# A change to a kernel

A Trainium2 kernel in raw Bass. Each change is traced through the code before it is run; then its result is given, and at the end why.

## The inputs

From the reference program:

~~~python
D_MODEL = 1024
BATCH = 1
SEQ = 2048
DEPTH = 1
MIX_WIDTH = D_MODEL
GROUP_WIDTH = MIX_WIDTH // 4
ATTN_HEADS = 4
ATTN_QK_DIM = GROUP_WIDTH // ATTN_HEADS // 2
ATTN_V_DIM = 2 * ATTN_QK_DIM
Q_BLOCK = 128
CONF_KERNEL = 31
SHORT_KERNEL = 3
POOL_WINDOWS = (2, 4, 8, 16)
POOL_GROUPS = len(POOL_WINDOWS)
POOL_GROUP_DIM = GROUP_WIDTH // POOL_GROUPS
D_FF = 4 * D_MODEL
EPS = 1e-6
N_MOD = 6
A_QK = ATTN_HEADS * 2 * ATTN_QK_DIM
A_V = ATTN_HEADS * ATTN_V_DIM
B_IN = 2 * GROUP_WIDTH
C_IN = 3 * GROUP_WIDTH
D_IN = GROUP_WIDTH
IN_WIDTH = 2 * A_QK + A_V + B_IN + C_IN + D_IN
IN_SPLITS = (A_QK, 2 * A_QK, 2 * A_QK + A_V, 2 * A_QK + A_V + B_IN, 2 * A_QK + A_V + B_IN + C_IN)
kernel_name = 'hybrid_parallel_headgroup_adaln_trunk'
_drawn_inputs = setup_inputs
def setup_inputs(seed: int = 0) -> dict:
    key = jax.random.key(seed)
    ks = jax.random.split(key, 24)
    f32 = jnp.float32
    nrm = lambda k, shape, sd: jax.random.normal(k, shape, f32) * sd
    L = DEPTH
    return {
        'x': nrm(ks[0], (BATCH, SEQ, D_MODEL), 1.0),
        'c': nrm(ks[1], (BATCH, D_MODEL), 1.0),
        'w_ada': nrm(ks[2], (L, D_MODEL, N_MOD * D_MODEL), D_MODEL ** -0.5),
        'b_ada': nrm(ks[3], (L, N_MOD * D_MODEL), 0.02),
        'norm1_g': 1.0 + nrm(ks[4], (L, D_MODEL), 0.02),
        'norm2_g': 1.0 + nrm(ks[5], (L, D_MODEL), 0.02),
        'w_in': nrm(ks[6], (L, D_MODEL, IN_WIDTH), D_MODEL ** -0.5),
        'w_out': nrm(ks[7], (L, MIX_WIDTH, D_MODEL), MIX_WIDTH ** -0.5),
        'q_norm_g': 1.0 + nrm(ks[8], (L, ATTN_QK_DIM), 0.02),
        'k_norm_g': 1.0 + nrm(ks[9], (L, ATTN_QK_DIM), 0.02),
        'lam_params': nrm(ks[10], (L, 4, ATTN_QK_DIM), 0.1),
        'attn_sub_g': 1.0 + nrm(ks[11], (L, ATTN_V_DIM), 0.02),
        'conf_dw_w': nrm(ks[12], (L, CONF_KERNEL, GROUP_WIDTH), CONF_KERNEL ** -0.5),
        'conf_dw_b': nrm(ks[13], (L, GROUP_WIDTH), 0.02),
        'conf_ln_g': 1.0 + nrm(ks[14], (L, GROUP_WIDTH), 0.02),
        'conf_ln_b': nrm(ks[15], (L, GROUP_WIDTH), 0.02),
        'short_conv_w': nrm(ks[16], (L, SHORT_KERNEL, GROUP_WIDTH), SHORT_KERNEL ** -0.5),
        'pool_w': nrm(ks[17], (L, POOL_GROUPS, POOL_GROUP_DIM, POOL_GROUP_DIM), POOL_GROUP_DIM ** -0.5),
        'pool_scale': 1.0 + nrm(ks[18], (L, GROUP_WIDTH), 0.1),
        'w_ff1': nrm(ks[19], (L, D_MODEL, D_FF), D_MODEL ** -0.5),
        'w_ff2': nrm(ks[20], (L, D_FF, D_MODEL), D_FF ** -0.5),
    }
def setup_inputs(seed=0):
    import zlib
    import numpy as np
    out = dict(_drawn_inputs(seed))
    spreads = {}
    factors = {'norm1_g': 3.268,
     'norm2_g': 14.17,
     'q_norm_g': 23.894,
     'k_norm_g': 22.683,
     'lam_params': 8.0,
     'attn_sub_g': 64.0,
     'conf_dw_b': 64.0,
     'conf_ln_g': 64.0,
     'conf_ln_b': 64.0,
     'pool_scale': 8.0}
    for name, (base, spread) in spreads.items():
        noise = np.random.default_rng([zlib.crc32(name.encode()), seed]).standard_normal(out[name].shape)
        drawn = base * np.exp(spread * noise) if base else spread * noise
        out[name] = __import__('jax').numpy.asarray(drawn.astype(out[name].dtype))
    for name, factor in factors.items():
        out[name] = (out[name] * factor).astype(out[name].dtype)
    return out
~~~

## The kernel

This version passes the check below. Parts that the changes do not touch are left out, as marked.

~~~python
from contextlib import ExitStack
import concourse.bass as bass
from concourse import mybir
F32 = mybir.dt.float32
F32R = mybir.dt.float32r
ALU = mybir.AluOpType
ACT = mybir.ActivationFunctionType
AX = mybir.AxisListType
P = 128
SEQ = 2048
D = 1024
DC = D // P
NT = SEQ // P
HALF = SEQ // 2
HT = HALF // P
BLK = 512
NB = HALF // BLK
GW = 256
GC = GW // P
D_FF = 4 * D
HEADS, QKD, VD = 4, 32, 64
MAPS = 2 * HEADS
# ... lines 23 to 25 left out
TAPS = 31
STAPS = 3
# ... lines 28 to 34 stand in the diff
KC_OUT = 4
FG = D_FF // GW
C_ITEMS = KC_OUT + 2 * FG
BROADCASTS = 10
R_C, R_B, R_N1, R_N2 = 0, 8, 56, 64
R_DWB, R_LNG, R_LNB, R_PSC, R_END1 = 72, 74, 76, 78, 80
# ... lines 41 to 54 stand in the diff
    out = [("stack", u // HEADS + 1, u % HEADS)] if u // HEADS + 1 < NT else []
    return out + [("att", j, f) for j in range(NT // 4) for f in range(GC) if u == 16 * j + 21 + f]
FILLS = [("stack", 0, f) for f in range(4)] + [x for u in range(STEPS) for x in fills_of(u)]
FILL_NO = {x: n for n, x in enumerate(FILLS)}
# ... lines 59 to 75 left out
def trunk(nc, x, c, w_ada, b_ada, norm1_g, norm2_g, w_in, w_out, q_norm_g, k_norm_g, lam_params,
# ... lines 77 to 79 left out
    with ctx:
        KB = 1024
        base = 16512
        def sb(name, kb, shape, dt=F32):
            return nc.alloc_sbuf_tensor_at("sb_" + name, shape, dt, offset=base + int(kb * KB))
# ... lines 85 to 91 left out
        ones_mean = sb("ones_mean", 1.5, [P, P])
        pool_blk = sb("pool_blk", 2, [P, GC, P])
        col1 = sb("col1", 3, [P, R_END1])
        col2 = sb("col2", 3.375, [P, R_END2])
# ... lines 96 to 99 left out
        silu_c = sb("silu_c", 5.125, [P, DC])
        gain1 = sb("gain1", 5.1875, [P, DC])
        shift1 = sb("shift1", 5.25, [P, DC])
        gain2 = sb("gain2", 5.3125, [P, DC])
        shift2 = sb("shift2", 5.375, [P, DC])
# ... lines 105 to 108 left out
        diag_sum = sb("diag_sum", 5.8125, [P, 2 * DC])
        eps_col, lam_neg = small[:, 0:1], small[:, 1:2]
        gate_row = sb("gate_row", 6, [P, 2, D])
# ... lines 112 to 116 left out
        gated = sb("gated", 126, [P, GC, HALF])
        acc = sb("acc", 134, [P, GC, HALF])
        at = 150
        x_in = [sb(f"x_in{s}", at + 4 * s, [P, D]) for s in range(2)]
        h_tmp = sb("h_tmp", 158, [P, DC, P])
        conf = sb("conf", 162, [P, GC, TAPS - 1 + HALF])
# ... lines 123 to 131 stand in the diff
        win_b = sb("win_b", 189.5, [P, POOL_HALO + BLK])
        ada = sb("ada", 191.75, [P, 2 * D])
        qk_sq = sb("qk_sq", 199.75, [P, BLK])
        qkv_out = [sb(f"qkv_out{s}", 201.75 + 2 * s, [P, BLK]) for s in range(2)]
# ... lines 136 to 162 left out
        psum = ctx.enter_context(nc.psum_tensor("ps", [P, 8, BLK], F32))
        ps_t = psum[:, 0:2, :].rearrange("p a b -> p (a b)").rearrange("p (k t) -> p k t", t=P)
        tab_ld, bc_ld, dve_chain, act_chain, pool_chain = [sem(n) for n in (
            "tab_ld", "bc_ld", "dve_chain", "act_chain", "pool_chain")]
# ... lines 167 to 170 left out
        ada_ld, ada_used = sem("ada_ld"), sem("ada_used")
# ... lines 172 to 179 left out
        proj_ready = sem("proj_ready")
        qsq_ready, qss_ready, qrms_ready, qn_ready = [sem(n) for n in (
            "qsq_ready", "qss_ready", "qrms_ready", "qn_ready")]
        qkv_ready, qkv_st = sem("qkv_ready"), [sem(f"qkv_st{s}") for s in range(2)]
        v_ready, gated_ready, conf_ready, conv_ready, prod_ready, short_ready = [sem(n) for n in (
            "v_ready", "gated_ready", "conf_ready", "conv_ready", "prod_ready", "short_ready")]
        lnd_ready, lnsq_ready, lnsd_ready, lnz_ready, lny_ready, lnsig_ready, lnout_ready = [sem(n) for n in (
            "lnd_ready", "lnsq_ready", "lnsd_ready", "lnz_ready", "lny_ready", "lnsig_ready", "lnout_ready")]
        ud_ready, win_ready, pool_y, halo_saved, poolout_ready = [sem(n) for n in (
            "ud_ready", "win_ready", "pool_y", "halo_saved", "poolout_ready")]
        stage_st, ln_st, mod2_ready = [sem("stage_st0"), sem("stage_st1")], sem("ln_st"), sem("mod2_ready")
# ... lines 191 to 204 left out
            "ff1_mm", "relu_ready", "sq_ready", "uhi_ready", "u_ready")]
        ff2_mm, ff2_read, out_st = [sem(n) for n in ("ff2_mm", "ff2_read", "out_st")]
# ... lines 207 to 213 stand in the diff
            kind, h, a, b = OUTS[o]
            if kind == "qk":
# ... lines 216 to 234 left out
        def used(w):
            h, i = divmod(w, NI)
            if i < 3:
                last = ("v", h, HT - 2, 0) if i == 2 else ("qk", h, HT - 1, 0)
            else:
# ... lines 240 to 248 stand in the diff
            return v_turn(h, t) % 2
        def stores_before_qk(n):
            return qk_turn(n) // 2
        def stores_before_v(h, t):
            return v_turn(h, t) // 2
        def stores_of_stage(n, short):
            return (2 * NB * GC * (n // (NB * GC)) + NB * GC * short + n % (NB * GC)) // 2
# ... lines 256 to 279 left out
        def _(sp):
# ... lines 281 to 300 left out
            def load_w_in(w):
                if w:
                    raw_free(w)
                c0 = ITEMS[w % NI][1]
                sp.dma_start(by_k8(w_raw[:, :]), w_in_v[:, :, c0:c0 + GW]).then_inc(w_ld, 16)
# ... lines 306 to 319 left out
            def load_ada(h, k):
                if h * DC + k:
                    sp.wait_ge(ada_used, h * DC + k)
                gate0, norm0 = (2 + 3 * h) * D, (3 + h) * D
                sp.dma_start(ada[:, 0:D], w_ada_v[:, k, gate0:gate0 + D]).then_inc(ada_ld, 16)
                sp.dma_start(ada[:, D:2 * D], w_ada_v[:, k, norm0:norm0 + D]).then_inc(ada_ld, 16)
            def store_qk(n):
                sp.wait_ge(qk_ready, n + 1)
                s = slot_of_qk(n)
                sp.dma_start(qkv_v[:, n, 0:2 * GW], qkv_out[s][:, :]).then_inc(qkv_st[s], 16)
            def store_v(h, t):
                s = slot_of_v(h, t)
                sp.wait_ge(v_ready, h * HT // 2 + t // 2 + 1)
                sp.dma_start(qkv_v[:, h * HT + t:h * HT + t + 2, 2 * GW:3 * GW],
                             qkv_out[s][:, :].rearrange("p (t d) -> p t d", t=2)).then_inc(qkv_st[s], 16)
            def store_mixer(h, chunk, ready):
                for b in range(NB):
                    for cc in range(GC):
                        n = chan_no(h, cc, b)
                        t0 = h * HALF + b * BLK
                        sp.wait_ge(ready, n + 1)
                        sp.dma_start(mix_v[:, chunk + cc, t0:t0 + BLK], stage[n % 2][:, :]).then_inc(stage_st[n % 2], 16)
# ... lines 342 to 381 stand in the diff
                sp.wait_ge(qkv_st[s], 16 * (NT + NT // 2) // 2)
                sp.wait_ge(stage_st[s], 16 * 4 * NB * GC // 2)
            sp.wait_ge(proj_ready, len(OUTS))
            sp.wait_ge(mod2_ready, 2)
            sp.wait_ge(h_ready, NT)
# ... lines 387 to 463 left out
        def _(pool):
            links = [0]
            def link(ins):
                links[0] += 1
                ins.then_inc(pool_chain, 1)
                pool.wait_ge(pool_chain, links[0])
# ... lines 470 to 487 left out
            def windows(n, cc):
# ... lines 489 to 494 left out
                last = pool.tensor_tensor(out=win_b[:, 3:end], in0=win_a[:, 3:end], in1=win_a[:, 1:end - 2], op=ALU.add)
                if cc:
                    link(last)
                    link(pool.tensor_tensor(out=win_a[:, 7:end], in0=win_b[:, 7:end], in1=win_b[:, 3:end - 4], op=ALU.add))
                    last = pool.tensor_tensor(out=win_b[:, 15:end], in0=win_a[:, 15:end], in1=win_a[:, 7:end - 8], op=ALU.add)
                last.then_inc(win_ready, 1)
            def ln_out(h):
                for b in range(NB):
# ... lines 503 to 509 stand in the diff
                if h:
                    ln_out(0)
                for b in range(NB):
# ... lines 513 to 515 left out
            def split_tail(n, a):
                pool.wait_ge(split_hi, 2 * n + a + 1)
                hi, lo = heads_tails(a)
                src = qk_in[n % 2][:, a, :].rearrange("p (m o d) -> p m o d", o=1, d=QKD).to_broadcast([P, MAPS, 2, QKD])
# ... lines 520 to 531 left out
        def _(act):
# ... lines 533 to 538 left out
            def w_in_head(w):
                w_head(w, w % 3, (w_ld, 16 * (w + 1)), used(w - 3) if w >= 3 else None)
# ... lines 541 to 544 left out
            def modulate(n, tmp, gain, shift):
                act.wait_ge(xt_ready, n + 1)
                if n:
                    act.wait_ge(h_ready, n)
                for k in range(DC):
                    last = A(tmp[:, k, :], ps_t[:, k, :], ACT.Identity, scale=gain[:, k:k + 1], bias=shift[:, k:k + 1])
                last.then_inc(hmod_ready, 1)
            def h_head(n, tmp):
                act.wait_ge(hmod_ready, n + 1)
                t = n % HT
                A(h_hi[:, :, t * P:(t + 1) * P], tmp[:, :, :], ACT.Copy).then_inc(hhi_ready, 1)
# ... lines 556 to 573 left out
            def qk_square(n):
                o = OUT_NO["qk", n // HT, n % HT, 0]
                act.wait_ge(proj_ready, o + 1)
                if n:
                    act.wait_ge(qss_ready, n)
                A(qk_sq[:, :], bank(o), ACT.Square).then_inc(qsq_ready, 1)
                act.wait_ge(qss_ready, n + 1)
# ... lines 581 to 603 stand in the diff
                        o = OUT_NO[kind, h, cc, b]
                        act.wait_ge(proj_ready, o + 1)
                        evacuate(o, cc, b, chan_no(h, cc, b))
            def to_ud(o, cc, b, n):
                if n >= GC:
                    act.wait_ge(halo_saved, n - GC + 1)
                A(ud[:, cc, POOL_HALO:], bank(o), ACT.Copy).then_inc(ud_ready, 1)
            def to_gated(func):
                def evacuate(o, cc, b, n):
                    A(gated[:, cc, b * BLK:(b + 1) * BLK], bank(o), func).then_inc(gated_ready, 1)
                return evacuate
            def to_pool_stage(o, cc, b, n):
# ... lines 616 to 662 stand in the diff
                if a == 0:
                    act.wait_ge(qk_ld[n % 2], 16 * (n // 2 + 1))
                if n:
                    act.wait_ge(x_fill, FILL_NO["stack", n - 1, 2 * a + 1] + 1)
                src = qk_in[n % 2][:, a, :].rearrange("p (m o d) -> p m o d", o=1, d=QKD).to_broadcast([P, MAPS, 2, QKD])
                A(hi, src, ACT.Copy).then_inc(split_hi, 1)
            def read_fill(x):
                kind, i, f = FILLS[x]
                act.wait_ge(x_fill, x + 1)
                if kind == "stack":
                    m0, src = 4 * (f % 2), psum[:, 7, :].rearrange("p (m t) -> p m t", m=4)
                    dst = q_stack[i % 2][:, m0:m0 + 4, :] if f < 2 else k_stack[:, m0:m0 + 4, i * P:(i + 1) * P]
# ... lines 675 to 796 left out
        def _(dve):
            V = nc.vector
            links = [0]
            def mark(ins):
                links[0] += 1
                ins.then_inc(dve_chain, 1)
                return links[0]
            def link(ins):
                dve.wait_ge(dve_chain, mark(ins))
# ... lines 806 to 817 left out
            def h_tail(n, tmp):
                t = n % HT
                dve.wait_ge(hhi_ready, n + 1)
                tok = slice(t * P, (t + 1) * P)
                V.tensor_tensor(out=h_lo[:, :, tok], in0=tmp[:, :, :], in1=f32(h_hi[:, :, tok]),
                                op=ALU.subtract).then_inc(h_ready, 1)
# ... lines 824 to 827 left out
            def w_in_tail(w):
                w_tail(w, w % 3)
# ... lines 830 to 833 left out
            def columns(rows, n, tmp):
                blocks = tmp.rearrange("p (m c) -> p m c", c=P)
                link(V.tensor_tensor(out=blocks, in0=rows.rearrange("p a n -> p (a n)").rearrange("p (m c) -> p m c", c=P),
                                     in1=ident[:, :].rearrange("p (o c) -> p o c", o=1).to_broadcast([P, n, P]), op=ALU.mult))
                link(V.tensor_reduce(out=diag_sum[:, 0:n], in_=blocks, axis=AX.X, op=ALU.add))
# ... lines 839 to 872 left out
            def qk_sums(n):
                dve.wait_ge(qsq_ready, n + 1)
                V.tensor_reduce(out=small[:, 32:48], in_=qk_sq[:, :].rearrange("p (a d) -> p a d", d=QKD),
                                axis=AX.X, op=ALU.add).then_inc(qss_ready, 1)
            def qk_normalise(n):
# ... lines 878 to 880 left out
                if stores_before_qk(n):
                    dve.wait_ge(qkv_st[s], 16 * stores_before_qk(n))
                r = small[:, 64:80].rearrange("p (a o) -> p a o", o=1).to_broadcast([P, 2 * MAPS, QKD])
                V.tensor_tensor(out=qkv_out[s][:, :].rearrange("p (a d) -> p a d", d=QKD),
# ... lines 885 to 922 stand in the diff
                y = pool_in[:, cc, b * BLK:(b + 1) * BLK]
                first = POOL_HALO if h == b == 0 else 0
                for part, win in ((slice(0, 64), win_a), (slice(64, P), win_b)):
# ... lines 926 to 930 left out
                    last = V.scalar_tensor_tensor(out=y[part, first:BLK], in0=win[part, POOL_HALO + first:],
                                                  scalar=inv_win[part, cc:cc + 1], in1=ud[part, cc, POOL_HALO + first:],
                                                  op0=ALU.mult, op1=ALU.subtract)
# ... lines 934 to 940 stand in the diff
                    n = h * HT + t
# ... lines 942 to 1030 stand in the diff
                i, s = u // HEADS, u % 3
                nch = len(sc_chunks(i))
# ... lines 1033 to 1176 left out
        def _(pe):
# ... lines 1178 to 1185 left out
            def transposes(n, src):
                pe.wait_ge(xn_ready, n + 1)
                if n:
                    pe.wait_ge(hmod_ready, n)
                for k in range(DC):
                    ins = nc.tensor.transpose(ps_t[:, k, :], src[:, k * P:(k + 1) * P], ident[:, :])
                ins.then_inc(xt_ready, 1)
# ... lines 1193 to 1195 left out
            nc.tensor.transpose(psum[:, 1, 0:R_END2], table2[:, :], ident[0:R_END2, 0:R_END2]).then_inc(tab_t, 1)
            pe.wait_ge(siluc_ready, 1)
            for k in range(DC):
                pe.wait_ge(ada0_ld[k % 4], 16 * (k // 4 + 1))
                for m in range(4):
                    ins = M(psum[:, 2 + m, :], silu_c[:, k:k + 1].to_broadcast([P, P]), ada_first[k % 4][:, m * BLK:(m + 1) * BLK],
                            start=(k == 0), stop=(k == DC - 1), skip_group_check=True)
                ins.then_inc(ada0_used if k < DC - 1 else mod1_mm, 1)
# ... lines 1204 to 1211 stand in the diff
                return by_k8(part[w % 3][:, :])
            def project_rows(h, t, w, dst):
# ... lines 1214 to 1223 stand in the diff
                        col, tok = slice(cc * P, (cc + 1) * P), slice(b * BLK, (b + 1) * BLK)
                        ins = mm3(bank(o), [(wh[:, k, col], wl[:, k, col], h_hi[:, k, tok], h_lo[:, k, tok])
                                            for k in range(DC)])
                        ins.then_inc(proj_ready, 1)
            def modulation(h, k):
# ... lines 1229 to 1258 stand in the diff
                    free(o)
                    item_ready(w0)
# ... lines 1261 to 1279 stand in the diff
                        free(o)
                        pe.wait_ge(pool_y, chan_no(h, cc, b) + 1)
                        if h == 0 and b == 0 and cc == 0:
# ... lines 1283 to 1294 stand in the diff
            def fill(x):
                kind, i, f = FILLS[x]
                if x:
                    pe.wait_ge(x_read, x)
                if kind == "stack":
                    a = f // 2
                    pe.wait_ge(split_lo, 2 * i + a + 1)
                    src = f32((k_split if a else q_split)[:, :, :, :]).rearrange("p m s d -> p m (s d)")
# ... lines 1303 to 1456 left out
~~~

## The check

Each version is built for the chip and then run in the instruction-level simulator with its race detector on. The run must end, and the outputs must be finite and agree with the reference within bounds. A version can fail by a data race, a semaphore race, a deadlock, NaN or inf, wrong values, a read of memory that it has not written, or a refusal by the build. The simulator fills memory that was never written with NaN and refuses most reads of bytes that still belong to an earlier tile.

## Change 1, to the kernel above

~~~diff
--- before.py
+++ after.py
@@ -28,7 +28,7 @@
 POOL_HALO = 16
 NEG = -1.0e30
 Q0, K0, V0, VAL0, GATE0, BG0, CG0, XC0, UD0 = range(0, 9 * GW, GW)
-ITEMS = [("q", Q0), ("k", K0), ("v", V0), ("ud", UD0), ("gate", GATE0), ("val", VAL0),
+ITEMS = [("q", Q0), ("k", K0), ("v", V0), ("gate", GATE0), ("val", VAL0), ("ud", UD0),
          ("cg", CG0), ("xc", XC0), ("bg", BG0)]
 NI = len(ITEMS)
 ITEM = DC * GW
@@ -41,14 +41,17 @@
 R_DWW, R_SW, R_END2 = 0, 62, 68
 def projections():
     chan = [(b, c) for b in range(NB) for c in range(GC)]
-    ln = lambda h: [("ln", h, b, s) for b in range(NB) for s in (0, 1)]
     out = []
+    def ln(h, b):
+        return [("ln", h, b, s) for s in (0, 1)]
     for h in range(2):
-        out += [("qk", h, t, 0) for t in range(HT)] + [("v", h, t, 0) for t in range(0, HT, 2)]
-        out += ln(0) if h else []
-        for kind in ("ud", "gate", "pool", "val", "cg", "xc", "bg"):
+        for t in range(0, HT, 2):
+            out += [("qk", h, t, 0), ("qk", h, t + 1, 0), ("v", h, t, 0)]
+        for kind in ("gate", "val", "ud", "cg", "pool", "xc", "bg"):
+            if h and kind in ("gate", "val", "bg"):
+                out += {"gate": ln(0, 0), "val": ln(0, 1), "bg": ln(1, 0)}[kind]
             out += [(kind, h, c, b) for b, c in chan]
-    return out + ln(1)
+    return out + ln(1, 1)
 UNITS = NT * HEADS
 STEPS = UNITS + 7
 def fills_of(u):
@@ -123,9 +126,9 @@
         halo2 = sb("halo2", 170.25, [P, GC, 2])
         prod = sb("prod", 170.5, [P, GC, 2 + HALF])
         pool_in = sb("pool_in", 170.5, [P, GC, HALF])
-        ln_sq = sb("ln_sq", 170.5, [P, GC, BLK])
-        ln_sig = sb("ln_sig", 174.5, [P, BLK])
-        ln_rs = sb("ln_rs", 176.5, [P, BLK])
+        ln_sq = [sb(f"ln_sq{h}", k, [P, GC, BLK]) for h, k in enumerate((170.5, 191.75))]
+        ln_sig = [sb(f"ln_sig{h}", k, [P, BLK]) for h, k in enumerate((174.5, 195.75))]
+        ln_rs = [sb(f"ln_rs{h}", k, [P, BLK]) for h, k in enumerate((176.5, 197.75))]
         stage = [sb(f"stage{s}", 179 + 2 * s, [P, BLK]) for s in range(2)]
         ud = sb("ud", 183, [P, GC, POOL_HALO + BLK])
         win_a = sb("win_a", 187.25, [P, POOL_HALO + BLK])
@@ -207,7 +210,7 @@
         OUTS = projections()
         OUT_NO = {o: n for n, o in enumerate(OUTS)}
         def bank(o):
-            return psum[:, 2 + o % 3, :]
+            return psum[:, (2, 3, 4, 7)[o % 4], :]
         def chan_no(h, cc, b):
             return (h * NB + b) * GC + cc
         def released(o):
@@ -240,9 +243,9 @@
                 last = (ITEMS[i][0], h, GC - 1, NB - 1)
             return proj_ready, OUT_NO[last] + 1
         def qk_turn(n):
-            return (n // HT) * (HT + HT // 2) + n % HT
+            return n // 2 * 3 + n % 2
         def v_turn(h, t):
-            return h * (HT + HT // 2) + HT + t // 2
+            return (h * HT + t) // 2 * 3 + 2
         def slot_of_qk(n):
             return qk_turn(n) % 2
         def slot_of_v(h, t):
@@ -342,40 +345,46 @@
             def store_ln(h):
                 sp.wait_ge(lnout_ready, GC * NB * (h + 1))
                 sp.dma_start(mix_v[:, 2:4, h * HALF:(h + 1) * HALF], acc[:, :, :]).then_inc(ln_st, 16)
+            def store_turn(n):
+                store_qk(n)
+                if n % 2:
+                    store_v(n // HT, n % HT - 1)
+            load_w_in(1)
             for h in range(2):
                 w0 = h * NI
                 for t in range(HT):
                     n = h * HT + t
                     if t == 0:
-                        load_w_in(w0 + 1)
-                    if t == 2:
                         load_w_in(w0 + 2)
                     if n + 2 < NT:
                         load_x(n + 2)
-                    if t >= 1:
-                        store_qk(n - 1)
-                load_ada(h, 0)
-                store_qk(h * HT + HT - 1)
-                load_w_in(w0 + 3)
-                for t in range(0, HT, 2):
-                    store_v(h, t)
+                    if t >= 2:
+                        store_turn(n - 2)
+                    if t == 2:
+                        load_w_in(w0 + 3)
+                    if t == 3:
+                        load_ada(h, 0)
+                store_turn(h * HT + HT - 2)
+                load_w_in(w0 + 4)
+                store_turn(h * HT + HT - 1)
                 load_ada(h, 1)
-                load_w_in(w0 + 4)
+                load_w_in(w0 + 5)
+                load_w_in(w0 + 6)
+                load_ada(h, 2)
+                load_ada(h, 3)
                 if h:
                     store_ln(0)
-                load_ada(h, 2)
-                load_w_in(w0 + 5)
-                load_ada(h, 3)
+                load_w_in(w0 + 7)
+                load_ada(h, 4)
+                load_w_in(w0 + 8)
+                load_ada(h, 5)
+                if h == 0:
+                    load_w_in(NI)
+                load_ada(h, 6)
                 store_mixer(h, 6, poolout_ready)
-                load_w_in(w0 + 6)
-                load_ada(h, 4)
-                load_w_in(w0 + 7)
-                load_ada(h, 5)
-                load_w_in(w0 + 8)
-                load_ada(h, 6)
+                load_ada(h, 7)
                 if h == 0:
-                    load_w_in(w0 + NI)
-                load_ada(h, 7)
+                    load_w_in(NI + 1)
                 store_mixer(h, 4, short_ready)
             store_ln(1)
             for s in range(2):
@@ -503,7 +512,7 @@
                     for cc in range(GC):
                         pool.wait_ge(lnsig_ready, chan_no(h, cc, b) + 1)
                         y = acc[:, cc, b * BLK:(b + 1) * BLK]
-                        pool.tensor_tensor(out=y, in0=y, in1=ln_sig[:, :], op=ALU.mult).then_inc(lnout_ready, 1)
+                        pool.tensor_tensor(out=y, in0=y, in1=ln_sig[h][:, :], op=ALU.mult).then_inc(lnout_ready, 1)
             for h in range(2):
                 for t in range(HT):
                     norm_gain(h * HT + t)
@@ -581,23 +590,22 @@
                 if n:
                     act.wait_ge(qn_ready, n)
                 A(small[:, 48:64], small[:, 32:48], ACT.Sqrt, bias=eps_col, scale=1.0 / QKD).then_inc(qrms_ready, 1)
-            def layer_norm(h):
-                for b in range(NB):
-                    m, blk = h * NB + b, slice(b * BLK, (b + 1) * BLK)
-                    act.wait_ge(lnd_ready, m + 1)
-                    A(ln_sq[:, :, :], acc[:, :, blk], ACT.Square).then_inc(lnsq_ready, 1)
-                    o = OUT_NO["ln", h, b, 1]
-                    act.wait_ge(proj_ready, o + 1)
-                    A(ln_rs[:, :], bank(o), ACT.Sqrt, bias=eps_col).then_inc(lnsd_ready, 1)
-                    act.wait_ge(lnz_ready, m + 1)
-                    for cc in range(GC):
-                        y, n = acc[:, cc, blk], GC * m + cc
-                        A(y, y, ACT.Identity, scale=col1[:, R_LNG + cc:R_LNG + cc + 1],
-                          bias=col1[:, R_LNB + cc:R_LNB + cc + 1]).then_inc(lny_ready, 1)
-                        act.wait_ge(lny_ready, n + 1)
-                        if n:
-                            act.wait_ge(lnout_ready, n)
-                        A(ln_sig[:, :], y, ACT.Sigmoid).then_inc(lnsig_ready, 1)
+            def layer_norm(h, b):
+                m, blk = h * NB + b, slice(b * BLK, (b + 1) * BLK)
+                act.wait_ge(lnd_ready, m + 1)
+                A(ln_sq[h][:, :, :], acc[:, :, blk], ACT.Square).then_inc(lnsq_ready, 1)
+                o = OUT_NO["ln", h, b, 1]
+                act.wait_ge(proj_ready, o + 1)
+                A(ln_rs[h][:, :], bank(o), ACT.Sqrt, bias=eps_col).then_inc(lnsd_ready, 1)
+                act.wait_ge(lnz_ready, m + 1)
+                for cc in range(GC):
+                    y, n = acc[:, cc, blk], GC * m + cc
+                    A(y, y, ACT.Identity, scale=col1[:, R_LNG + cc:R_LNG + cc + 1],
+                      bias=col1[:, R_LNB + cc:R_LNB + cc + 1]).then_inc(lny_ready, 1)
+                    act.wait_ge(lny_ready, n + 1)
+                    if n:
+                        act.wait_ge(lnout_ready, n)
+                    A(ln_sig[h][:, :], y, ACT.Sigmoid).then_inc(lnsig_ready, 1)
             def each_block(kind, h, evacuate):
                 for b in range(NB):
                     for cc in range(GC):
@@ -616,47 +624,55 @@
                 if n >= 2:
                     act.wait_ge(stage_st[n % 2], 16 * stores_of_stage(n, False))
                 A(stage[n % 2][:, :], bank(o), ACT.Copy, scale=col1[:, R_PSC + cc:R_PSC + cc + 1]).then_inc(poolout_ready, 1)
+            def copy_v(h, t):
+                o, s = OUT_NO["v", h, t, 0], slot_of_v(h, t)
+                act.wait_ge(proj_ready, o + 1)
+                if stores_before_v(h, t):
+                    act.wait_ge(qkv_st[s], 16 * stores_before_v(h, t))
+                A(qkv_out[s][:, :], bank(o), ACT.Copy).then_inc(v_ready, 1)
             for h in range(2):
                 w0 = h * NI
                 for t in range(HT):
                     n = h * HT + t
+                    if t + 1 < HT:
+                        modulate(n + 1, h_tmp, gain1, shift1)
+                        h_head(n + 1, h_tmp)
                     if n + 2 < NT:
                         rms_root(n + 2)
                     if t:
                         qk_square(n - 1)
-                    if t + 1 < HT:
-                        modulate(n + 1, h_tmp, gain1, shift1)
-                        h_head(n + 1, h_tmp)
-                    if t == 2:
+                    if t >= 2 and t % 2 == 0:
+                        copy_v(h, t - 2)
+                    if t == 0:
                         w_in_head(w0 + 2)
+                w_in_head(w0 + 3)
                 qk_square(h * HT + HT - 1)
-                w_in_head(w0 + 3)
-                for t in range(0, HT, 2):
-                    o, s = OUT_NO["v", h, t, 0], slot_of_v(h, t)
-                    act.wait_ge(proj_ready, o + 1)
-                    act.wait_ge(qkv_st[s], 16 * stores_before_v(h, t))
-                    A(qkv_out[s][:, :], bank(o), ACT.Copy).then_inc(v_ready, 1)
+                copy_v(h, HT - 2)
+                w_in_head(w0 + 4)
                 if h:
-                    layer_norm(0)
-                w_in_head(w0 + 4)
-                each_block("ud", h, to_ud)
+                    layer_norm(0, 0)
                 w_in_head(w0 + 5)
                 if h:
                     act.wait_ge(prod_ready, NB * GC * h)
                 each_block("gate", h, to_gated(ACT.Sigmoid))
+                w_in_head(w0 + 6)
+                if h:
+                    layer_norm(0, 1)
+                w_in_head(w0 + 7)
+                each_block("ud", h, to_ud)
+                w_in_head(w0 + 8)
+                act.wait_ge(conf_ready, NB * GC * (h + 1))
+                each_block("cg", h, to_gated(ACT.Copy))
                 each_block("pool", h, to_pool_stage)
-                w_in_head(w0 + 6)
-                act.wait_ge(conf_ready, NB * GC * (h + 1))
-                w_in_head(w0 + 7)
-                each_block("cg", h, to_gated(ACT.Copy))
-                w_in_head(w0 + 8)
                 if h == 0:
                     w_in_head(NI)
+                    w_in_head(NI + 1)
                     modulate(HT, h_tmp, gain1, shift1)
                     act.wait_ge(*used(NI - 1))
                     h_head(HT, h_tmp)
-                    w_in_head(NI + 1)
-            layer_norm(1)
+                else:
+                    layer_norm(1, 0)
+            layer_norm(1, 1)
             act.wait_ge(proj_ready, len(OUTS))
             def split_head(n, a):
                 hi, lo = heads_tails(a)
@@ -885,38 +901,40 @@
                                 in0=bank(OUT_NO["qk", n // HT, n % HT, 0]).rearrange("p (a d) -> p a d", d=QKD),
                                 in1=r, op=ALU.mult).then_inc(qn_ready, 1)
             def conv_taps(h):
-                marks = []
-                for j in range(TAPS):
-                    for cc in range(GC):
-                        w, src, dst = col2[:, R_DWW + GC * j + cc:R_DWW + GC * j + cc + 1], conf[:, cc, j:j + HALF], acc[:, cc, :]
-                        if j == 0:
-                            if h and cc == 0:
-                                dve.wait_ge(ln_st, 16)
-                            ins = V.tensor_scalar(dst, src, w, col1[:, R_DWB + cc:R_DWB + cc + 1], ALU.mult, ALU.add)
-                        else:
-                            dve.wait_ge(dve_chain, marks[-GC])
-                            ins = V.scalar_tensor_tensor(out=dst, in0=src, scalar=w, in1=dst, op0=ALU.mult, op1=ALU.add)
-                        if j == TAPS - 1 and cc == GC - 1:
-                            ins.then_inc(conv_ready, 1)
-                        else:
-                            marks.append(mark(ins))
-                        yield
-                dve.wait_ge(conv_ready, h + 1)
+                for b in range(NB):
+                    marks = []
+                    dve.wait_ge(conf_ready, NB * GC * h + GC * (b + 1))
+                    for j in range(TAPS):
+                        for cc in range(GC):
+                            w = col2[:, R_DWW + GC * j + cc:R_DWW + GC * j + cc + 1]
+                            src, dst = conf[:, cc, b * BLK + j:b * BLK + j + BLK], acc[:, cc, b * BLK:(b + 1) * BLK]
+                            if j == 0:
+                                if h and b == 0 and cc == 0:
+                                    dve.wait_ge(ln_st, 16)
+                                ins = V.tensor_scalar(dst, src, w, col1[:, R_DWB + cc:R_DWB + cc + 1], ALU.mult, ALU.add)
+                            else:
+                                dve.wait_ge(dve_chain, marks[-GC])
+                                ins = V.scalar_tensor_tensor(out=dst, in0=src, scalar=w, in1=dst, op0=ALU.mult, op1=ALU.add)
+                            if j == TAPS - 1 and cc == GC - 1:
+                                ins.then_inc(conv_ready, 1)
+                            else:
+                                marks.append(mark(ins))
+                            yield
+                dve.wait_ge(conv_ready, NB * (h + 1))
                 link(V.tensor_copy(conf[:, :, 0:TAPS - 1], conf[:, :, HALF:HALF + TAPS - 1]))
             def pump(taps, n):
                 for _ in range(n):
                     next(taps, None)
-            def layer_norm(h):
-                for b in range(NB):
-                    blk = slice(b * BLK, (b + 1) * BLK)
-                    o = OUT_NO["ln", h, b, 0]
-                    dve.wait_ge(proj_ready, o + 1)
-                    V.tensor_tensor(out=acc[:, 0, blk], in0=acc[:, 0, blk], in1=bank(o), op=ALU.subtract)
-                    V.tensor_tensor(out=acc[:, 1, blk], in0=acc[:, 1, blk], in1=bank(o), op=ALU.subtract).then_inc(lnd_ready, 1)
-                    dve.wait_ge(lnsd_ready, h * NB + b + 1)
-                    link(V.reciprocal(ln_rs[:, :], ln_rs[:, :]))
-                    V.tensor_tensor(out=acc[:, 0, blk], in0=acc[:, 0, blk], in1=ln_rs[:, :], op=ALU.mult)
-                    V.tensor_tensor(out=acc[:, 1, blk], in0=acc[:, 1, blk], in1=ln_rs[:, :], op=ALU.mult).then_inc(lnz_ready, 1)
+            def layer_norm(h, b):
+                blk = slice(b * BLK, (b + 1) * BLK)
+                o = OUT_NO["ln", h, b, 0]
+                dve.wait_ge(proj_ready, o + 1)
+                V.tensor_tensor(out=acc[:, 0, blk], in0=acc[:, 0, blk], in1=bank(o), op=ALU.subtract)
+                V.tensor_tensor(out=acc[:, 1, blk], in0=acc[:, 1, blk], in1=bank(o), op=ALU.subtract).then_inc(lnd_ready, 1)
+                dve.wait_ge(lnsd_ready, h * NB + b + 1)
+                link(V.reciprocal(ln_rs[h][:, :], ln_rs[h][:, :]))
+                V.tensor_tensor(out=acc[:, 0, blk], in0=acc[:, 0, blk], in1=ln_rs[h][:, :], op=ALU.mult)
+                V.tensor_tensor(out=acc[:, 1, blk], in0=acc[:, 1, blk], in1=ln_rs[h][:, :], op=ALU.mult).then_inc(lnz_ready, 1)
             def pooled(h, cc, b):
                 n = chan_no(h, cc, b)
                 dve.wait_ge(win_ready, n + 1)
@@ -934,7 +952,40 @@
                 last.then_inc(pool_y, 1)
                 dve.wait_ge(pool_y, n + 1)
                 V.tensor_copy(ud[:, cc, 0:POOL_HALO], ud[:, cc, BLK:BLK + POOL_HALO]).then_inc(halo_saved, 1)
+            def in_prod(h, cc, b):
+                o = OUT_NO["xc", h, cc, b]
+                dve.wait_ge(proj_ready, o + 1)
+                dve.wait_ge(gated_ready, (2 * h + 1) * NB * GC + GC * b + cc + 1)
+                V.tensor_tensor(out=prod[:, cc, STAPS - 1 + b * BLK:STAPS - 1 + (b + 1) * BLK], in0=bank(o),
+                                in1=gated[:, cc, b * BLK:(b + 1) * BLK], op=ALU.mult).then_inc(prod_ready, 1)
+            def short(h, cc, b):
+                n = chan_no(h, cc, b)
+                y = stage[n % 2][:, :]
+                dve.wait_ge(stage_st[n % 2], 16 * stores_of_stage(n, True))
+                for j in range(STAPS):
+                    w = col2[:, R_SW + GC * j + cc:R_SW + GC * j + cc + 1]
+                    src = prod[:, cc, b * BLK + j:b * BLK + j + BLK]
+                    if j == 0:
+                        link(V.tensor_scalar(y, src, w, None, ALU.mult))
+                    else:
+                        link(V.scalar_tensor_tensor(out=y, in0=src, scalar=w, in1=y, op0=ALU.mult, op1=ALU.add))
+                o = OUT_NO["bg", h, cc, b]
+                dve.wait_ge(proj_ready, o + 1)
+                V.tensor_tensor(out=y, in0=y, in1=bank(o), op=ALU.mult).then_inc(short_ready, 1)
+            def read_modulation(h):
+                dve.wait_ge(ada_used, DC * (h + 1))
+                V.tensor_tensor(out=gate_row[:, h, :], in0=gate_row[:, h, :],
+                                in1=psum[:, 5:7, :].rearrange("p a n -> p (a n)"), op=ALU.add)
+                columns(psum[:, 0:2, :], DC, h_tmp[:, :, :].rearrange("p k t -> p (k t)"))
+                r = R_B + (3 + h) * DC
+                if h == 0:
+                    V.tensor_tensor(out=shift2[:, :], in0=diag_sum[:, 0:DC], in1=col1[:, r:r + DC], op=ALU.add).then_inc(mod2_ready, 1)
+                else:
+                    link(V.tensor_tensor(out=gain2[:, :], in0=diag_sum[:, 0:DC], in1=col1[:, r:r + DC], op=ALU.add))
+                    V.scalar_tensor_tensor(out=gain2[:, :], in0=gain2[:, :], scalar=1.0, in1=col1[:, R_N2:R_DWB],
+                                           op0=ALU.add, op1=ALU.mult).then_inc(mod2_ready, 1)
             taps = iter(())
+            blocks = [(cc, b) for b in range(NB) for cc in range(GC)]
             for h in range(2):
                 w0 = h * NI
                 for t in range(HT):
@@ -942,89 +993,67 @@
                     if n + 2 < NT:
                         dve.wait_ge(x_ld[n % 2], 16 * ((n + 2) // 2 + 1))
                         mean_square(n + 2, x_in[n % 2])
-                    if t:
-                        qk_sums(n - 1)
+                    if t + 1 < HT:
+                        h_tail(n + 1, h_tmp)
                     if n + 2 < NT:
                         normalise(n + 2, x_in[n % 2][:, :], x_in[n % 2][:, :])
                     if t:
+                        qk_sums(n - 1)
                         qk_normalise(n - 1)
-                    if t + 1 < HT:
-                        h_tail(n + 1, h_tmp)
-                    if t == 2:
+                    if t == 0:
                         w_in_tail(w0 + 2)
                     pump(taps, 2)
+                w_in_tail(w0 + 3)
                 qk_sums(h * HT + HT - 1)
                 qk_normalise(h * HT + HT - 1)
-                w_in_tail(w0 + 3)
-                pump(taps, 3 * TAPS)
+                w_in_tail(w0 + 4)
+                pump(taps, 9 * TAPS)
                 if h:
-                    layer_norm(0)
-                w_in_tail(w0 + 4)
-                for b in range(NB):
-                    for cc in range(GC):
-                        pooled(h, cc, b)
+                    layer_norm(0, 0)
                 w_in_tail(w0 + 5)
-                for b in range(NB):
-                    if b == 1:
-                        w_in_tail(w0 + 6)
-                    for cc in range(GC):
-                        blk = slice(b * BLK, (b + 1) * BLK)
-                        o = OUT_NO["val", h, cc, b]
-                        dve.wait_ge(proj_ready, o + 1)
-                        dve.wait_ge(gated_ready, 2 * h * NB * GC + GC * b + cc + 1)
-                        V.tensor_tensor(out=conf[:, cc, TAPS - 1 + b * BLK:TAPS - 1 + (b + 1) * BLK], in0=bank(o),
-                                        in1=gated[:, cc, blk], op=ALU.mult).then_inc(conf_ready, 1)
-                dve.wait_ge(conf_ready, NB * GC * (h + 1))
-                taps = conv_taps(h)
-                pump(taps, 2)
+                w_in_tail(w0 + 6)
+                if h:
+                    layer_norm(0, 1)
+                for cc, b in blocks:
+                    blk = slice(b * BLK, (b + 1) * BLK)
+                    o = OUT_NO["val", h, cc, b]
+                    dve.wait_ge(proj_ready, o + 1)
+                    dve.wait_ge(gated_ready, 2 * h * NB * GC + GC * b + cc + 1)
+                    V.tensor_tensor(out=conf[:, cc, TAPS - 1 + b * BLK:TAPS - 1 + (b + 1) * BLK], in0=bank(o),
+                                    in1=gated[:, cc, blk], op=ALU.mult).then_inc(conf_ready, 1)
+                    if (cc, b) == (GC - 1, 0):
+                        taps = conv_taps(h)
+                    if b or cc == GC - 1:
+                        pump(taps, 6)
                 w_in_tail(w0 + 7)
                 pump(taps, 16)
+                for cc, b in blocks:
+                    if (cc, b) == (0, 1):
+                        w_in_tail(w0 + 8)
+                    pooled(h, cc, b)
+                    pump(taps, 7)
                 dve.wait_ge(proj_ready, OUT_NO["pool", h, GC - 1, NB - 1] + 1)
                 link(V.tensor_copy(prod[:, :, 0:STAPS - 1], halo2[:, :, :]))
-                w_in_tail(w0 + 8)
-                for b in range(NB):
-                    for cc in range(GC):
-                        blk = slice(b * BLK, (b + 1) * BLK)
-                        o = OUT_NO["xc", h, cc, b]
-                        dve.wait_ge(proj_ready, o + 1)
-                        dve.wait_ge(gated_ready, (2 * h + 1) * NB * GC + GC * b + cc + 1)
-                        V.tensor_tensor(out=prod[:, cc, STAPS - 1 + b * BLK:STAPS - 1 + (b + 1) * BLK], in0=bank(o),
-                                        in1=gated[:, cc, blk], op=ALU.mult).then_inc(prod_ready, 1)
-                        pump(taps, 4)
+                for cc, b in blocks:
+                    in_prod(h, cc, b)
+                    if h == 0 and cc == b == 0:
+                        w_in_tail(NI)
+                    pump(taps, 7)
                 dve.wait_ge(prod_ready, NB * GC * (h + 1))
+                read_modulation(h)
+                if h:
+                    layer_norm(1, 0)
+                for cc, b in blocks:
+                    short(h, cc, b)
+                    if h == 0 and cc == b == 0:
+                        w_in_tail(NI + 1)
+                    if h or (cc, b) != blocks[-1]:
+                        pump(taps, 5)
                 if h == 0:
-                    w_in_tail(NI)
-                for b in range(NB):
-                    for cc in range(GC):
-                        n = chan_no(h, cc, b)
-                        y = stage[n % 2][:, :]
-                        dve.wait_ge(stage_st[n % 2], 16 * stores_of_stage(n, True))
-                        for j in range(STAPS):
-                            w = col2[:, R_SW + GC * j + cc:R_SW + GC * j + cc + 1]
-                            src = prod[:, cc, b * BLK + j:b * BLK + j + BLK]
-                            if j == 0:
-                                link(V.tensor_scalar(y, src, w, None, ALU.mult))
-                            else:
-                                link(V.scalar_tensor_tensor(out=y, in0=src, scalar=w, in1=y, op0=ALU.mult, op1=ALU.add))
-                        o = OUT_NO["bg", h, cc, b]
-                        dve.wait_ge(proj_ready, o + 1)
-                        V.tensor_tensor(out=y, in0=y, in1=bank(o), op=ALU.mult).then_inc(short_ready, 1)
-                        pump(taps, 4)
-                link(V.tensor_copy(halo2[:, :, :], prod[:, :, HALF:HALF + STAPS - 1]))
-                dve.wait_ge(ada_used, DC * (h + 1))
-                V.tensor_tensor(out=gate_row[:, h, :], in0=gate_row[:, h, :],
-                                in1=psum[:, 5:7, :].rearrange("p a n -> p (a n)"), op=ALU.add)
-                r = R_B + (3 + h) * DC
-                if h == 0:
-                    V.tensor_tensor(out=shift2[:, :], in0=psum[:, 7, 0:DC], in1=col1[:, r:r + DC], op=ALU.add).then_inc(mod2_ready, 1)
                     h_tail(HT, h_tmp)
-                    w_in_tail(NI + 1)
-                else:
-                    link(V.tensor_tensor(out=gain2[:, :], in0=psum[:, 7, 0:DC], in1=col1[:, r:r + DC], op=ALU.add))
-                    V.scalar_tensor_tensor(out=gain2[:, :], in0=gain2[:, :], scalar=1.0, in1=col1[:, R_N2:R_DWB],
-                                           op0=ALU.add, op1=ALU.mult).then_inc(mod2_ready, 1)
-            pump(taps, 3 * TAPS)
-            layer_norm(1)
+                    link(V.tensor_copy(halo2[:, :, :], prod[:, :, HALF:HALF + STAPS - 1]))
+            pump(taps, 9 * TAPS)
+            layer_norm(1, 1)
             dve.wait_ge(proj_ready, len(OUTS))
             dve.wait_ge(ln_st, 32)
             def read_scores(u):
@@ -1204,8 +1233,8 @@
             pe.wait_ge(tab_col, 2)
             transposes(0, x_in[0])
             def free(o):
-                if o >= 3:
-                    pe.wait_ge(*released(o - 3))
+                if o >= 4:
+                    pe.wait_ge(*released(o - 4))
             def item_ready(w):
                 pe.wait_ge(wlo_ready, w + 1)
             def w8(w, part):
@@ -1214,10 +1243,12 @@
                 tok = slice(t * P, (t + 1) * P)
                 wh, wl = w8(w, w_hi), w8(w, w_lo)
                 return mm3(dst, [(h_hi[:, k, tok], h_lo[:, k, tok], wh[:, k, :], wl[:, k, :]) for k in range(DC)])
-            def project_cols(kind, h, w):
+            def project_cols(kind, h, w, middle=lambda: None):
                 item_ready(w)
                 wh, wl = w8(w, w_hi), w8(w, w_lo)
                 for b in range(NB):
+                    if b:
+                        middle()
                     for cc in range(GC):
                         o = OUT_NO[kind, h, cc, b]
                         free(o)
@@ -1229,30 +1260,34 @@
                 pe.wait_ge(ada_ld, 32 * (h * DC + k + 1))
                 if h and k == 0:
                     pe.wait_ge(mod2_ready, 1)
-                for n in range(2):
-                    M(psum[:, 5 + n, :], silu_c[:, k:k + 1].to_broadcast([P, P]), ada[:, n * BLK:(n + 1) * BLK],
-                      start=(k == 0), stop=(k == DC - 1), skip_group_check=True)
-                for m in range(DC):
-                    ins = M(psum[:, 7, m:m + 1], ada[:, D + m * P:D + (m + 1) * P], silu_c[:, k:k + 1],
-                            start=(k == 0 and m == 0), stop=(k == DC - 1), skip_group_check=True)
+                for n, to in enumerate((5, 6, 0, 1)):
+                    ins = M(psum[:, to, :], silu_c[:, k:k + 1].to_broadcast([P, P]), ada[:, n * BLK:(n + 1) * BLK],
+                            start=(k == 0), stop=(k == DC - 1), skip_group_check=True)
                 ins.then_inc(ada_used, 1)
-            def layer_norm(h):
-                pe.wait_ge(conv_ready, h + 1)
-                for b in range(NB):
-                    for s in (0, 1):
-                        o = OUT_NO["ln", h, b, s]
-                        free(o)
-                        if s:
-                            pe.wait_ge(lnsq_ready, h * NB + b + 1)
-                        for cc in range(GC):
-                            src = ln_sq[:, cc, :] if s else acc[:, cc, b * BLK:(b + 1) * BLK]
-                            ins = M(bank(o), ones_mean[:, :], src, start=(cc == 0), stop=(cc == GC - 1))
-                        ins.then_inc(proj_ready, 1)
+            def layer_norm(h, b):
+                pe.wait_ge(conv_ready, h * NB + b + 1)
+                for s in (0, 1):
+                    o = OUT_NO["ln", h, b, s]
+                    free(o)
+                    if s:
+                        pe.wait_ge(lnsq_ready, h * NB + b + 1)
+                    for cc in range(GC):
+                        src = ln_sq[h][:, cc, :] if s else acc[:, cc, b * BLK:(b + 1) * BLK]
+                        ins = M(bank(o), ones_mean[:, :], src, start=(cc == 0), stop=(cc == GC - 1))
+                    ins.then_inc(proj_ready, 1)
+            def project_v(h, t):
+                o = OUT_NO["v", h, t // 2 * 2, 0]
+                if t % 2 == 0:
+                    free(o)
+                return project_rows(h, t, h * NI + 2, bank(o)[:, t % 2 * GW:(t % 2 + 1) * GW])
+            def next_tile():
+                pe.wait_ge(mod2_ready, 1)
+                transposes(HT, x_in[HT % 2])
             for h in range(2):
                 w0 = h * NI
                 for t in range(HT):
                     n = h * HT + t
-                    if n + 1 < NT:
+                    if t + 1 < HT:
                         transposes(n + 1, x_in[(n + 1) % 2])
                     o = OUT_NO["qk", h, t, 0]
                     pe.wait_ge(h_ready, n + 1)
@@ -1261,19 +1296,26 @@
                     project_rows(h, t, w0, bank(o)[:, 0:GW])
                     item_ready(w0 + 1)
                     project_rows(h, t, w0 + 1, bank(o)[:, GW:2 * GW]).then_inc(proj_ready, 1)
-                item_ready(w0 + 2)
-                for t in range(0, HT, 2):
-                    o = OUT_NO["v", h, t, 0]
-                    free(o)
-                    project_rows(h, t, w0 + 2, bank(o)[:, 0:GW])
-                    project_rows(h, t + 1, w0 + 2, bank(o)[:, GW:2 * GW]).then_inc(proj_ready, 1)
+                    if t == 1:
+                        item_ready(w0 + 2)
+                        project_v(h, 0)
+                    if t:
+                        ins = project_v(h, t)
+                        if t % 2:
+                            ins.then_inc(proj_ready, 1)
                 modulation(h, 0)
                 if h:
-                    layer_norm(0)
-                project_cols("ud", h, w0 + 3)
-                modulation(h, 1)
-                project_cols("gate", h, w0 + 4)
+                    layer_norm(0, 0)
+                project_cols("gate", h, w0 + 3, lambda: modulation(h, 1))
                 modulation(h, 2)
+                if h:
+                    layer_norm(0, 1)
+                project_cols("val", h, w0 + 4)
+                modulation(h, 3)
+                project_cols("ud", h, w0 + 5)
+                modulation(h, 4)
+                project_cols("cg", h, w0 + 6)
+                modulation(h, 5)
                 for b in range(NB):
                     for cc in range(GC):
                         o = OUT_NO["pool", h, cc, b]
@@ -1283,12 +1325,13 @@
                             pe.wait_ge(bc_ld, 16 * BROADCASTS)
                         M(bank(o), pool_blk[:, cc, :], pool_in[:, cc, b * BLK:(b + 1) * BLK],
                           start=True, stop=True).then_inc(proj_ready, 1)
-                modulation(h, 3)
-                for k, (kind, i) in enumerate((("val", 5), ("cg", 6), ("xc", 7), ("bg", 8))):
-                    project_cols(kind, h, w0 + i)
-                    modulation(h, 4 + k)
-            layer_norm(1)
-            for o in range(len(OUTS) - 3, len(OUTS)):
+                project_cols("xc", h, w0 + 7, lambda: modulation(h, 6))
+                modulation(h, 7)
+                if h:
+                    layer_norm(1, 0)
+                project_cols("bg", h, w0 + 8, (lambda: None) if h else next_tile)
+            layer_norm(1, 1)
+            for o in range(len(OUTS) - 4, len(OUTS)):
                 pe.wait_ge(*released(o))
             pe.wait_ge(mod2_ready, 2)
             pe.wait_ge(hmod_ready, NT)
~~~

### Trace

1. Hunks in order.
 - ITEMS is reordered to q, k, v, gate, val, ud, cg, xc, bg.
 - `projections()` interleaves qk/v and splits ln by block.
 - ln_sq/ln_sig/ln_rs are doubled; copy 1 sits at 191.75–199.75 KiB.
 - `bank(o)` cycles 2, 3, 4, 7.
 - `qk_turn`/`v_turn` are renumbered.
 - SP's order of loads and stores is rewritten.
 - Pool uses `ln_sig[h]`.
 - ACT: `layer_norm(h, b)`, `copy_v`, new loop order.
 - DVE: conv taps per block, `in_prod`, `short`, `read_modulation` through banks 0–1, new loop order.
 - PE: `free` distance 4, modulation in banks 5, 6, 0, 1, `project_v`, `next_tile`, final release of four.

2. Does PE issue outputs in the OUTS order that `proj_ready` counts? For t=0,1 it issues qk0 (o=0), qk1 (o=1), then both halves of v0 (o=2). At t=2 it issues qk2 (o=3) and the first half of v2 (o=5, no increment). At t=3 come qk3 (o=4) and the second half of v2 with its increment. The counts agree. Bank index 5%4=1 differs from 4%4=0, so the open v bank is not qk3's. The second half's start clears bits over the whole bank, but the first half is already complete, and the Trainium skill (PSUM) says only bits are cleared, not data. For h=1 the PE order ln(0,0), gate, ln(0,1), val, ud, cg, pool, xc, ln(1,0), bg, ln(1,1) matches the list.

3. Can `free(5)` at t=2 stall? It needs released(1), which is qk1 normalised. DVE at t=2 runs mean_square(4), h_tail(3), normalise(4), qk_sums(1), qk_normalise(1). h_tail(3) needs ACT's h_head(3), fed by PE's transposes(3), issued before qk2 in that trip. No cycle.

4. Output slots: turns are qk0=0, qk1=1, v0=2, qk2=3, qk3=4, v2=5; v(1,0) gets 4*3+2=14. SP stores in exactly that order. qk_normalise(3), turn 4 on slot 0, waits for two stores, qk0 and v0; SP issues v0 in store_turn(1) at t=3, after copy_v(0,0) of ACT's t=2. copy_v(h=0, t=6), turn 11, waits for five stores on slot 1, the last being qk6 in store_turn(6), which precedes `load_w_in(w0 + 4)`. The 24 turns give 12 per slot, equal to the closing wait.

5. Weight ring: each head w waits on used(w-3). w0+3 needs qk7, w0+5 needs the last v, w0+6 gate, w0+7 val, w0+8 ud, NI cg, NI+1 xc. ACT reaches each after evacuating what PE needs to get there: w0+7 precedes ud, but val is released by DVE. DVE's `w_in_tail(w0 + 8)` comes after pooled (0,0) and (1,0). ACT's ud evacuations n=2 and n=3 need halo_saved 1 and 2, exactly those two, so head 8 can follow. Heads, tails and loads share one order, and NI+1's load follows tail NI in the first in_prod trip. The body of `raw_free` is left out; its call order is respected.

6. Is there a cycle through SP's ada loads? load_ada(h,2) waits on modulation(h,1), inside gate after block 0; gate needs only items up to w0+3. load_ada(h,5) follows load w0+8, whose predecessor tail w0+7 precedes ud pooling. load_ada(h,6) waits on modulation 5, before pool, so store_mixer(6) follows without needing xc. load_ada(h,7) needs modulation 6 in mid xc, whose banks come from ACT's pool evacuations; those need only the mixer stores preceding it. Each closes.

7. Modulation in banks 0 and 1 shares memory with transposes. modulation(0,0) is after h_ready 8, hence after ACT read tile 7. Tile 8's transposes were withdrawn from t=7 (`t + 1 < HT`) and moved to `next_tile`, which waits mod2_ready 1, signalled after the linked `columns` read. Bank 0 holds ada columns 1024–1535 and bank 1 the rest; the diagonal extraction gives element m*128+p in column m. `columns` scribbles on h_tmp, while ACT's modulate(8) needs xt_ready 9, downstream of mod2_ready. modulation(1,0) waits mod2_ready 1 and h_ready 16. The multiply's only PSUM input is in0, legal for VectorE.

8. Conv taps: 124 yields per half, block 0 taking 62. Pumps give 6+6+6=18, then 16 (34), pooled 28 (62), in_prod 28 (90), shorts 15 or 20. Block 0 reads conf up to column 30+512=542, and val block 1 writes from 30+512=542, so they are disjoint. `marks` resets per block; at j=1, `marks[-GC]` names the same channel's j=0. In h=1 the old generator is drained by 16 plus 279 before ln(0,0), running its halo copy before the next val. conv_ready becomes 1 and 2, then 3 and 4; PE waits h*2+b+1. For ln(1,0), 90 taps already exceed 62.

9. Could h=1's first tap overwrite acc early? It waits ln_st 16. SP reaches store_ln(0) after load_ada(1,3), which needs modulation(1,2), issued after gate; lnout_ready 4 needs ln(0,1), which all engines run before val. No dependency on those taps.

10. ln copy 0 shares bytes with prod and pool_in. It is used in h=1 after prod's last read (linked halo2 copy, then lnd_ready), and pooled in h=1 follows the tap's ln_st wait. Copy 1 lies on ada exactly: 4+2+2=8 KiB. ACT's Square into it waits lnd_ready 3, after DVE's read_modulation(1), which waits ada_used 16. Every byte has a writer: Square, Sqrt and Sigmoid precede the reads of ln_sq, ln_rs and ln_sig.

11. After projection, could attention overwrite copy 1 while Pool reads ln_sig[1]? SP's store_ln(1) waits lnout_ready 8 before it proceeds, ACT's split waits on qk_ld, and DVE waits ln_st 32. The attention addresses are left out, but these waits cover the printed paths.

12. Bank 7 was modulation's and is now an output bank; modulation no longer touches it, and PE ends by waiting on the last four releases. Gated reuse keeps `prod_ready` (h=1) and `conf_ready` waits. Short's stage wait is 2, 2, 3, 3 for n=0..3, met by the pool stores; the h=1 start is 6.

13. load_ada(0,0) now occurs at t=3, after store_turn(1). By then qk tiles exist, so the first modulation, which produced gain1, is complete. Whether other prologue scratch shares ada's bytes is in omitted lines.

14. Forecast: the counts, banks and queue orders close. The riskiest new access is modulation accumulating in banks 0 and 1, closed by `pe.wait_ge(mod2_ready, 1)` in `next_tile`. Residual doubt lies in omitted aliases. A pass is expected.

Verdict before the run: it passes the check (chance of passing: 83 in 100).

### Result

The version passed the check.

## Why change 1 passed

A near version deadlocked:

~~~text
DeadlockException: Deadlock detected!
simulate(): machine quiescent with 57 timeline(s) still parked — deadlock:
  core 0 I-1126: parked on SemWait { wait: SyncWait { sync_type: semaphore, id: 159, ant_name: Some("halo_saved"), wait_mode: sem_ge_imm, wait_value: Some(1), wait_reg: None }, receive_overhead_ns: 8 }
  core 0 I-269: parked on SemWait { wait: SyncWait { sync_type: semaphore, id: 133, ant_name: Some("whi_ready"), wait_mode: sem_ge_imm, wait_value: Some(9), wait_reg: None }, receive_overhead_ns: 0 }
[cut]
~~~

From that version to this one:

~~~diff
--- before.py
+++ after.py
@@ -1027,9 +1027,10 @@
                         pump(taps, 6)
                 w_in_tail(w0 + 7)
-                pump(taps, 24)
-                w_in_tail(w0 + 8)
+                pump(taps, 16)
                 for cc, b in blocks:
+                    if (cc, b) == (0, 1):
+                        w_in_tail(w0 + 8)
                     pooled(h, cc, b)
-                    pump(taps, 5)
+                    pump(taps, 7)
                 dve.wait_ge(proj_ready, OUT_NO["pool", h, GC - 1, NB - 1] + 1)
                 link(V.tensor_copy(prod[:, :, 0:STAPS - 1], halo2[:, :, :]))
~~~

The easiest place to break is the `ud` stretch, where ACT and DVE serve each other both ways. ACT runs `each_block("ud", h, to_ud)` and only then `w_in_head(w0 + 8)`. In `to_ud`, `act.wait_ge(halo_saved, n - GC + 1)` asks for 1 at n=2 and 2 at n=3 in the first half. DVE raises `halo_saved` at the end of each `pooled`.

The near version put `w_in_tail(w0 + 8)` ahead of every `pooled`. DVE then needs head 8, which ACT issues after all four evacuations, while ACT at n=2 needs the first `pooled`. The message shows the two semaphores of this cycle: `halo_saved` awaiting 1 (likely ACT) and `whi_ready` awaiting 9, the count that head 8 raises (the body of `w_tail` is left out).

This version calls the tail under `if (cc, b) == (0, 1):`. `blocks` runs (0,0), (1,0), (0,1), (1,1), so two `pooled` calls come first and `halo_saved` reaches 2. That serves n=2 and n=3, ACT reaches head 8, and the tail can proceed. In the second half n=4 to 7 ask for 3 to 6: four increments stand from the first half and two new ones complete 6.

The rule comes from the code: each engine's wait must be met by work that its partner can reach first. The changed pump counts only move taps.

On a chip. No chip run of this version is shown, and a pass in the simulator leaves that open.

The trace in hindsight. The forecast was right. Step 5 decided it: it named the `halo_saved` values 1 and 2, and found that two `pooled` calls precede `w_in_tail(w0 + 8)`, the order that the near version lacked.

Step 12 is false in "met by the pool stores". Four pool stores give two per stage slot, which meets the waits of 2. The waits of 3 at n=2 and n=3 also need the store of short n=0 or n=1, from `store_mixer(h, 4, short_ready)`.

Steps 2 (`mm3`), 5 (`raw_free`), 11 (attention addresses) and 13 (prologue scratch) leaned partly on left-out lines. The pass settles those doubts for the simulator only.

To carry over. When a change reorders weight tails among per-block work on two engines, list for each wait the partner's call that meets it, and check that the partner can reach that call without passing a wait on the first engine's later work.
